# A change to a kernel

A Trainium2 kernel in raw Bass. Each change is traced through the code before it is run; then its result is given, and at the end why.

## The inputs

From the reference program:

~~~python
D_MODEL = 1024
BATCH = 1
SEQ = 256
DEPTH = 2
PLE_DIM = 256
EPS = 1e-6
CHUNK = 64
ROPE_THETA = 10000.0
RET_HEADS = 4
RET_DK = 128
RET_DV = 256
RET_QK = RET_HEADS * RET_DK
RET_V = RET_HEADS * RET_DV
GDN_HEADS = 8
GDN_DK = 128
GDN_DV = 128
GDN_QK = GDN_HEADS * GDN_DK
GDN_V = GDN_HEADS * GDN_DV
GDN_CONV_DIM = 2 * GDN_QK + GDN_V
CONV_WIDTH = 4
D_FF = 2816
N_EXPERTS = 8
TOP_K = 2
D_FF_EXPERT = 1408
N_DENSE = (DEPTH + 1) // 2
N_MOE = DEPTH // 2
OFF_RQ = RET_QK
OFF_RK = OFF_RQ + RET_QK
OFF_RV = OFF_RK + RET_V
OFF_RG = OFF_RV + RET_V
OFF_GQKV = OFF_RG + GDN_CONV_DIM
OFF_GZ = OFF_GQKV + GDN_V
OFF_GA = OFF_GZ + GDN_HEADS
OFF_GB = OFF_GA + GDN_HEADS
OFF_MG_RET = OFF_GB + D_MODEL
D_IN = OFF_MG_RET + D_MODEL
SPLIT_IDX = (OFF_RQ, OFF_RK, OFF_RV, OFF_RG, OFF_GQKV, OFF_GZ, OFF_GA, OFF_GB, OFF_MG_RET)
N_MIXERS = 2
N_A_LAYERS = (DEPTH + 1) // 2
N_B_LAYERS = DEPTH // 2
HG_EXPAND = 128
HG_HEADS = D_MODEL // HG_EXPAND
HG_KDIM = HG_EXPAND
HG_CHUNK = 32
def setup_inputs(seed=0):
    out = dict(first_inputs(seed))
    for name, value in second_inputs(seed + 1).items():
        if name != "x":
            out[name + "_2"] = value
    return out
def setup_inputs(seed=0):
    import zlib
    import numpy as np
    out = dict(_drawn_inputs(seed))
    spreads = {}
    factors = {'norm_ple': 8.0}
    for name, (base, spread) in spreads.items():
        noise = np.random.default_rng([zlib.crc32(name.encode()), seed]).standard_normal(out[name].shape)
        drawn = base * np.exp(spread * noise) if base else spread * noise
        out[name] = jnp.asarray(drawn.astype(out[name].dtype))
    for name, factor in factors.items():
        out[name] = (out[name] * factor).astype(out[name].dtype)
    return out
~~~

## The kernel

This version passes the check below. Parts that the changes do not touch are left out, as marked.

~~~python
from contextlib import ExitStack
import numpy as np
import concourse.bass as bass
from concourse import mybir
F32 = mybir.dt.float32
U32 = mybir.dt.uint32
I32 = mybir.dt.int32
ALU = mybir.AluOpType
ACT = mybir.ActivationFunctionType
AX = mybir.AxisListType.X
P = 128
T = 256
TT = T // P
D = 1024
KT = D // P
DEPTH = 2
# ... lines 17 to 28 left out
R = 6
SLOT = 2048
NEG = -1.0e30
def shape_constants():
    i = np.arange(P)
    f = np.float32
    up = (i[:, None] <= i[None, :]).astype(f)
    sup = (i[:, None] < i[None, :]).astype(f)
    one = np.ones((P, P), f)
    c = {"ident": np.eye(P, dtype=f),
         "mI": np.concatenate([up, one, up], 1), "mS": np.concatenate([sup, one, sup], 1)}
    lg = np.log1p(-np.exp2(-5.0 - np.arange(RET_H)))
    for h in range(RET_H):
        rel = i[None, :] - i[:, None]
        dg = np.where(rel >= 0, np.exp(np.maximum(rel, 0) * lg[h]), 0.0)
        off = np.exp((rel + P) * lg[h])
        c[f"ret{h}"] = (np.concatenate([dg, off, dg], 1) * P ** -0.5).astype(f)
    for n in range(7):
        b = 1 << n
        same = (i[:, None] // (2 * b)) == (i[None, :] // (2 * b))
        c[f"mg{n}"] = (same & ((i[:, None] // b) % 2 == 0) & ((i[None, :] // b) % 2 == 1)).astype(f)
    for n, d in enumerate(DIL):
        diff = i[:, None] - i[None, :]
        dg = (diff >= 0) & (diff % d == 0)
        off = (diff % d == 0) & (((diff + P) // d <= P))
# ... lines 54 to 72 stand in the diff
    return c
def cols(v):
    return v.reshape(-1, P).T
def host_layout(x):
    consts = shape_constants()
    b = {n: consts.pop(n) for n in ("ident", "mI", "mhalf", "eps")}
# ... lines 79 to 81 left out
    b["first"] = np.zeros((P, 0), np.float32)
    b.update(consts)
    for l in range(DEPTH):
# ... lines 85 to 89 left out
        b[f"conv{l}"] = x["conv_w"][l].reshape(4, 24, P).transpose(2, 1, 0).reshape(P, 96)
        b[f"alog{l}"] = np.broadcast_to(x["a_log"][l][None, :], (P, GH))
        b[f"dtb{l}"] = np.broadcast_to(x["dt_bias"][l][None, :], (P, GH))
        b[f"wab{l}"] = x["w_in"][l][:, OFF_GA:OFF_MR].reshape(KT, P, 16).transpose(1, 0, 2).reshape(P, P)
        b[f"pT{l}"] = x["p"][l, 0].T.reshape(2, P, T).transpose(1, 0, 2).reshape(P, 2 * T)
# ... lines 95 to 97 left out
    b["router"] = x["router"][0].reshape(KT, P, EXPERTS).transpose(1, 0, 2).reshape(P, KT * EXPERTS)
# ... lines 99 to 101 left out
def build(nc, columns, ins, out, unit_freed):
    ctx = ExitStack()
    with ctx:
# ... lines 105 to 113 left out
        h = sb("h", [P, KT, T])
        xn = sb("xn", [P, TT, D])
        uT = sb("uT", [P, KT, T])
# ... lines 117 to 119 left out
        def col(name, a=0, b=None):
            o, w = columns[name]
            return small[:, o + a:o + (w if b is None else b)]
# ... lines 123 to 125 left out
        ident, ones = col("ident"), col("mI", P, T)
        triu = col("mI", 0, P)
        triu_ones = col("mI", 0, T)
        eps, mhalf = col("eps"), col("mhalf")
# ... lines 130 to 148 left out
        psum_full = sem("psum_full")
# ... lines 150 to 155 left out
        rope_in, rope_cos, rope_out = sem("rope_in"), sem("rope_cos"), sem("rope_out")
# ... lines 157 to 192 left out
        def slab_list():
            def wide(name, w, k0, n, c0, c):
                slabs.append((name, w[k0:k0 + n * P, c0:c0 + c].rearrange("(k p) c -> p k c", p=P), n, c))
            def linear(name, w, c0, width, kt=KT):
# ... lines 197 to 201 left out
            for l in range(DEPTH):
# ... lines 203 to 211 left out
                linear(f"mggdn{l}", w, OFF_MG, D)
                linear(f"brgdn{l}", ins["w_br_gdn"][l], 0, D)
                linear(f"wo{l}", ins["w_out"][l], 0, D)
                ffn(f"ffn{l}", DENSE_E if l % 2 == 0 else EXPERTS)
                wide(f"ple{l}", ins["w_ple"][l], 0, 2, 0, D)
                linear(f"plg{l}", ins["w_ple_gate"][l], 0, D)
            for l in range(DEPTH):
                if l % 2 == 0:
                    w = ins["hgrn_w_in_2"][0]
                    linear("hq", w, 0, D)
                    linear("hf", w, D, D)
                    linear("hv", w, 2 * D, D)
                    linear("hgt", w, 3 * D, D)
                    linear("ho", ins["hgrn_w_out_2"][0], 0, D)
                else:
                    w = ins["attn_w_in_2"][0]
                    for g in range(3):
                        for j in range(3):
                            linear(f"at{g}{j}", w, (3 * g + j) * D, D)
                    linear("ao", ins["attn_w_out_2"][0], 0, D)
                ffn(f"sffn{l}", DENSE_E)
        slab_list()
        def ffn_weights(name):
# ... lines 235 to 237 left out
            elif name == "ffn1":
# ... lines 239 to 270 left out
        def tick(s_, by=1):
            ticks[id(s_)] = ticks.get(id(s_), 0) + by
            last[0] = (s_, ticks[id(s_)])
            if s_ is psum_full:
                full_at[current[0]] = last[0]
            return s_
        def take_unit(pe, name, slot=None):
            if slot is None:
                slot = next_slot[0] % ring_pairs[0]
                next_slot[0] = slot + 1
            slot_of[name], pair_before[name] = slot, holds.get(slot)
            holds[slot] = current[0] = name
            if pair_before[name] in freed:
                k_, v_ = freed[pair_before[name]]
                pe.wait_ge(by_name[k_], v_)
            return ps[slot]
        def filled(name):
            full_at[name] = last[0]
        def full(eng, name):
            eng.wait_ge(*full_at[name])
            return ps[slot_of[name]]
        def free(name):
            freed_now[name] = (name_of[id(last[0][0])], last[0][1])
# ... lines 294 to 314 left out
        def linear_t(pe, slab, unit, src=uT, first=None, early=False):
            acc = take_unit(pe, unit)
            for half in range(2):
                w = take_slab(pe, slab)
                for m in range(4):
                    mm = linear_t_tile(pe, acc, w, half, m, src, first if m == 0 else None)
                    if early and half == 1 and m == 1:
                        mm.then_inc(tick(psum_full), 1)
# ... lines 323 to 325 left out
        def linear_t_tile(pe, acc, w, half, m, src, first=None):
# ... lines 327 to 333 left out
        def linear_n(pe, slab, unit, src=uT, halves=2):
            acc = take_unit(pe, unit)
# ... lines 336 to 349 left out
        def u_wait(pe, name, k):
            if name in MOD_BEFORE:
                pe.wait_ge(u_shift, KT * list(MOD_BEFORE).index(name) + k + 1)
            else:
                pe.wait_ge(u_ready, KT * U_ORDER.index(name) + k + 1)
# ... lines 355 to 357 left out
        def sq_dve(dve, name, i):
            n, sqb = S_ORDER.index(name), squares(name)
            dve.wait_ge(sq_done, 4 * n + i + 1)
            if i == 0:
                dstep(dve, dve.tensor_tensor(half_sum, flat8(sqb)[:, 0:2 * T], flat8(sqb)[:, 2 * T:4 * T], ALU.add))
                dstep(dve, dve.tensor_tensor(sq_acc, half_sum[:, 0:T], half_sum[:, T:2 * T], ALU.add))
            elif i == 1:
                dstep(dve, dve.tensor_tensor(sq_acc, sq_acc, sqb[:, 4, :], ALU.add))
                dstep(dve, dve.tensor_tensor(sq_acc, sq_acc, sqb[:, 5, :], ALU.add))
            else:
                dve.tensor_tensor(sq_acc, sq_acc, sqb[:, 6, :], ALU.add).then_inc(tick(sq_sum), 1)
        def stat_pe(pe, name):
            n, sqb = S_ORDER.index(name), squares(name)
            acc = take_unit(pe, f"st{name}")
# ... lines 372 to 379 left out
            mm.then_inc(tick(psum_full), 1)
            acc = take_unit(pe, f"rb{name}")
            pe.wait_ge(diag_done, n + 1)
            pe.matmul(acc[:, 0:T], ones, rdiag, start=True, stop=True).then_inc(tick(psum_full), 1)
        def stat_dve(dve, name):
            n = S_ORDER.index(name)
            dve.tensor_scalar(msq, full(dve, f"st{name}")[:, 0:2], 1.0 / D, EPS, ALU.mult, ALU.add).then_inc(tick(ms_done), 1)
# ... lines 387 to 396 left out
        def turn_pe(pe, name, src):
            pe.wait_ge(nat_ready, T_ORDER.index(name) + 1)
            for half in range(2):
                acc = take_unit(pe, f"t{half}{name}")
# ... lines 401 to 404 left out
                mm.then_inc(tick(psum_full), 1)
        def turn_dve(dve, name, dst, gain, shift=None, same=False):
            unit = f"t0{name}"
            acc = full(dve, unit)
            for k in range(4):
                g = gain[:, 0:1] if same else gain[:, k:k + 1]
                if shift is None:
                    i_ = dve.tensor_scalar(dst[:, k, :], acc[:, k * T:(k + 1) * T], g, None, ALU.mult)
                else:
                    i_ = dve.tensor_scalar(dst[:, k, :], acc[:, k * T:(k + 1) * T], g, shift[:, k:k + 1], ALU.mult, ALU.add)
            i_.then_inc(tick(t_ready_lo), 1)
            free(unit)
        def turn_act(act, name, dst, gain, shift=None, same=False):
            unit = f"t1{name}"
            acc = full(act, unit)
            for k in range(4):
                g = gain[:, 0:1] if same else gain[:, 4 + k:5 + k]
                b = 0.0 if shift is None else shift[:, 4 + k:5 + k]
                i_ = act.activation(dst[:, 4 + k, :], acc[:, k * T:(k + 1) * T], ACT.Identity, bias=b, scale=g)
# ... lines 424 to 435 left out
        def shift_act(act, name, shift):
# ... lines 437 to 439 left out
            for k in range(KT):
                act.wait_ge(u_mul, KT * list(MOD_BEFORE).index(name) + k + 1)
                act.activation(uT[:, k, :], uT[:, k, :], ACT.Identity, bias=shift[:, k:k + 1]).then_inc(tick(u_shift), 1)
        def norm_dve(dve, name, gain, shift=None):
            rb = stat_dve(dve, name)
            for k in range(KT):
                i_ = dve.scalar_tensor_tensor(uT[:, k, :], h[:, k, :], gain[:, k:k + 1], rb, ALU.mult, ALU.mult)
                i_.then_inc(tick(u_ready if shift is None else u_mul), 1)
            free(f"rb{name}")
        H_BEFORE = {"ffn0": 1, "ple0": 2, "mix1": 3, "ffn1": 4, "ple1": 5, "final": 6,
                    "smix0": 7, "sffn0": 8, "smix1": 9, "sffn1": 10}
# ... lines 451 to 463 stand in the diff
                act.wait_ge(rope_out, n - 1)
            i_ = act.activation(rope_x[n % 2], acc[:, :], ACT.Copy)
            i_.then_inc(tick(rope_in), 1)
            free(unit)
        def rope_pool(pool, n, dst, cos):
# ... lines 469 to 484 stand in the diff
        o_ret = area(4, 2048).rearrange("p (t d) -> p t d", t=TT)
        o_gdn = area(6, 2048).rearrange("p (t d) -> p t d", t=TT)
        cv = area(8, 6144).rearrange("p (k t) -> p k t", t=T)
        vb = area(14, 2048).rearrange("p (t d) -> p t d", t=TT)
        oT = xn.rearrange("p t d -> p (t d)").rearrange("p (k t) -> p k t", t=T)
        s_ret = [area(16 + k * 0.375, 384) for k in range(2)]
# ... lines 491 to 510 left out
        gbeta = small_tile(32).rearrange("p (n c) -> p n c", c=4)
        RET_ORDER = ["s0", "s1", "o0", "s2", "o1", "s3", "o2", "o3"]
        def mixer_pe(pe, l):
            stat_pe(pe, f"mix{l}")
            for j in range(2):
                linear_t(pe, f"rqk{l}", f"rqk{l}{j}", first=None if j else f"mix{l}")
            if l == 0:
# ... lines 518 to 524 stand in the diff
            pe.wait_ge(ret_v, 2 * l + 2)
            for what in RET_ORDER:
                n = int(what[1])
                acc = take_unit(pe, f"ret{what}{l}")
                if what[0] == "s":
                    q, k = (qk_ret[:, (4 * a + n) * T:(4 * a + n + 1) * T] for a in range(2))
                    pe.matmul(acc[:, 0:T], k[:, 0:P], q, start=True, stop=True)
# ... lines 532 to 539 left out
                mm.then_inc(tick(psum_full), 1)
                if what == "o1":
                    linear_t(pe, f"gqkv{l}", f"gqkv{l}0")
            for j in range(6):
                if j:
                    linear_t(pe, f"gqkv{l}", f"gqkv{l}{j}")
                if j < 2:
                    continue
                pe.wait_ge(sq_out, 4 * l + j - 1)
                acc = take_unit(pe, f"nrm{l}{j - 2}")
# ... lines 550 to 552 left out
                mm.then_inc(tick(psum_full), 1)
            acc = take_unit(pe, f"ab{l}")
            wab = col(f"wab{l}").rearrange("p (k c) -> p k c", c=16)
            for t in range(TT):
                for k in range(KT):
                    mm = pe.matmul(acc[:, t * 16:(t + 1) * 16], uT[:, k, t * P:(t + 1) * P], wab[:, k, :],
                                   start=(k == 0), stop=(k == KT - 1))
            mm.then_inc(tick(psum_full), 1)
# ... lines 561 to 563 left out
            for t in range(TT):
                acc = take_unit(pe, f"v{l}{t}")
                for n in range(GH):
                    mm = pe.transpose(acc[:, n * P:(n + 1) * P], cv[:, 16 + n, t * P:(t + 1) * P], ident)
                mm.then_inc(tick(psum_full), 1)
            pe.wait_ge(g_ready, l + 1)
            acc = take_unit(pe, f"gc{l}")
# ... lines 571 to 574 left out
            mm.then_inc(tick(psum_full), 1)
# ... lines 576 to 590 left out
        def beside_pe(pe, l, i):
# ... lines 592 to 598 left out
            if i % 8 == 0:
                take_unit(pe, unit, 3)
# ... lines 601 to 606 left out
        def solve_pe(pe, l, half):
            def spread(n):
                i = l * GH + n
                pe.wait_ge(ab_bc, i + 1)
                acc = take_unit(pe, f"sp{l}{n}")
# ... lines 612 to 615 left out
                pe.matmul(acc[:, 640:768], b[:, 3, :], ident, start=True, stop=True).then_inc(tick(psum_full), 1)
            def gram(n):
                i = l * GH + n
                pe.wait_ge(kb_out, i + 1)
                acc = take_unit(pe, f"gr{l}{n}")
# ... lines 621 to 624 left out
                pe.matmul(acc[:, 768:896], k[:, P:T], q[:, P:T], start=True, stop=True).then_inc(tick(psum_full), 1)
# ... lines 626 to 639 left out
            acc = take_unit(pe, f"x0{l}{half}")
            for i in range(8):
                mm = pe.transpose(acc[:, i * P:(i + 1) * P], XT[:, i, :], ident)
            mm.then_inc(tick(psum_full), 1)
            for lev in range(1, 7):
                pe.wait_ge(c_out, 7 * s + lev + 1)
                pe.wait_ge(x_out, 13 * s + 2 * lev)
                acc = take_unit(pe, f"m{lev}{l}{half}")
                for i in range(8):
                    mm = pe.matmul(acc[:, i * P:(i + 1) * P], CT[:, i, :], X[:, i, :], start=True, stop=True)
                mm.then_inc(tick(psum_full), 1)
                beside_pe(pe, l, 24 * half + 10 + 2 * lev)
                pe.wait_ge(m_out, 6 * s + lev)
                if lev < 6:
                    acc = take_unit(pe, f"p{lev}{l}{half}")
                    for i in range(8):
                        mm = pe.matmul(acc[:, i * P:(i + 1) * P], XT[:, i, :], MS[:, i, :], start=True, stop=True)
                    mm.then_inc(tick(psum_full), 1)
                acc = take_unit(pe, f"q{lev}{l}{half}")
                for i in range(8):
                    mm = pe.matmul(acc[:, i * P:(i + 1) * P], MS[:, i, :], XT[:, i, :], start=True, stop=True)
                mm.then_inc(tick(psum_full), 1)
                beside_pe(pe, l, 24 * half + 11 + 2 * lev)
            pe.wait_ge(x_out, 13 * s + 13)
            acc = take_unit(pe, f"u1{l}{half}")
# ... lines 665 to 667 left out
            mm.then_inc(tick(psum_full), 1)
            pe.wait_ge(u_out, 2 * s + 1)
            acc = take_unit(pe, f"r{l}{half}")
            for i in range(HALF):
                mm = pe.matmul(acc[:, i * P:(i + 1) * P], AT[:, i, P:T], U1[:, i * P:(i + 1) * P], start=True, stop=True)
            mm.then_inc(tick(psum_full), 1)
            pe.wait_ge(r_out, s + 1)
            acc = take_unit(pe, f"u2{l}{half}")
# ... lines 676 to 678 left out
            mm.then_inc(tick(psum_full), 1)
            pe.wait_ge(u_out, 2 * s + 2)
            acc = take_unit(pe, f"o{l}{half}")
# ... lines 682 to 687 left out
            mm.then_inc(tick(psum_full), 1)
        def mixer_act(act, l):
# ... lines 690 to 704 left out
            for j in range(6):
# ... lines 706 to 710 left out
                if j == 0:
                    act.wait_ge(rope_out, 2 * l + 2)
# ... lines 713 to 716 left out
                w = col(f"conv{l}")
# ... lines 718 to 728 left out
            act.activation(nea, col(f"alog{l}"), ACT.Exp).then_inc(tick(ab_abs), 1)
# ... lines 730 to 740 left out
            turn_act(act, f"oret{l}", oT, col(f"ret_gn{l}"))
# ... lines 742 to 763 left out
            turn_act(act, f"ogdn{l}", oT, col(f"gdn_gn{l}"), same=True)
# ... lines 765 to 786 left out
            free(unit)
            act.activation(root, root, ACT.Exp, scale=-0.5).then_inc(tick(nrm_root), 1)
        def mixer_dve(dve, l):
            if l == 0:
                for i in range(3):
                    sq_dve(dve, "mix0", i)
            norm_dve(dve, f"mix{l}", col(f"norm_mix{l}"))
# ... lines 794 to 800 stand in the diff
                acc = full(dve, unit)
                if what[0] == "s":
                    i_ = dve.tensor_tensor(s_ret[n % 2], acc[:, 0:384], col(f"ret{n}"), ALU.mult)
                    i_.then_inc(tick(ret_s), 1)
                    free(unit)
                    continue
                for t in range(TT):
# ... lines 808 to 812 left out
                for t in range(TT):
                    i_ = dve.tensor_scalar(brs[:, t:t + 1], bag[:, 2 * t + 1:2 * t + 2], EPS, None, ALU.add)
# ... lines 815 to 835 left out
            for j in range(6):
# ... lines 837 to 840 left out
                w = col(f"conv{l}")
                for tap in (2, 1, 0):
                    for a in range(4):
                        c = (4 * j + a) * 4 + tap
                        i_ = dve.scalar_tensor_tensor(cacc[j % 2][:, a, :], cin[j % 2][:, a, tap:tap + T], w[:, c:c + 1],
                                                      cacc[j % 2][:, a, :], ALU.mult, ALU.add)
# ... lines 847 to 853 left out
            dve.tensor_tensor(g2(gx), ga, col(f"dtb{l}").unsqueeze(1).broadcast_to([P, TT, GH]), ALU.add).then_inc(tick(ab_x), 1)
# ... lines 855 to 857 left out
            i_ = dve.scalar_tensor_tensor(gx, gx, 0.0, gab, ALU.max, ALU.add)
            dstep(dve, i_)
            free(f"ab{l}")
            i_ = dve.scalar_tensor_tensor(gbeta[:, :, 0:2].rearrange("p c t -> p t c"), g2(gx), -1.0,
                                     nea.unsqueeze(1).broadcast_to([P, TT, GH]), ALU.mult, ALU.mult)
            i_.then_inc(tick(g_ready), 1)
            dve.wait_ge(g_ready, l + 1)
            for t in range(TT):
                unit = f"v{l}{t}"
                acc = full(dve, unit)
                i_ = dve.tensor_tensor(vb[:, t, :].rearrange("p (n c) -> p n c", c=P), acc[:, :].rearrange("p (n c) -> p n c", c=P),
                                       gbeta[:, :, 2 + t].unsqueeze(2).broadcast_to([P, GH, P]), ALU.mult)
# ... lines 870 to 875 left out
            turn_dve(dve, f"oret{l}", oT, col(f"ret_gn{l}"))
            for half in range(2):
                solve_dve(dve, l, half)
            turn_dve(dve, f"ogdn{l}", oT, col(f"gdn_gn{l}"), same=True)
# ... lines 880 to 882 left out
        def merge_dve(dve, l, br, j):
# ... lines 884 to 894 left out
            else:
                dstep(dve, dve.tensor_tensor(btmp, acc[:, :], gate, ALU.mult))
                free(unit)
                dve.tensor_tensor(m, m, btmp, ALU.add).then_inc(tick(merged_out), 1)
        def add_h(dve, units, following):
            for i, (a, b) in enumerate(PARTS):
# ... lines 901 to 907 left out
                dve.tensor_tensor(hh, hh, acc[:, (a % 4) * T:(a % 4 + b - a) * T], ALU.add).then_inc(tick(h_new), 1)
# ... lines 909 to 913 left out
        def solve_dve(dve, l, half):
# ... lines 915 to 937 left out
            idb = ident.unsqueeze(1).broadcast_to([P, 8, P])
# ... lines 939 to 970 left out
        def head_norm_dve(dve, n, unit, gated, hsqr):
            dve.wait_ge(hn_sq, n + 1)
            dstep(dve, dve.tensor_reduce(hsum[:, 0:8], hsqr.rearrange("p (n c) -> p n c", c=P), AX, ALU.add))
            dve.tensor_scalar(hms[:, 0:8], hsum[:, 0:8], 1.0 / P, EPS, ALU.mult, ALU.add).then_inc(tick(hn_ms), 1)
            dve.wait_ge(hn_rs, n + 1)
            acc = full(dve, unit)
            i_ = dve.tensor_tensor(hsqr.rearrange("p (n c) -> p n c", c=P), acc[:, :].rearrange("p (n c) -> p n c", c=P),
                                   hrs[:, 0:8].unsqueeze(2).broadcast_to([P, 8, P]), ALU.mult)
# ... lines 979 to 985 left out
        def mixer_pool(pool, l):
# ... lines 987 to 989 left out
            for j in range(2):
                rope_pool(pool, 2 * l + j, qk_ret[:, j * 1024:(j + 1) * 1024], col("cos1"))
# ... lines 992 to 995 left out
            for half in range(2):
                s = 2 * l + half
                h0 = half * HALF
                def spread(n):
                    if l * GH + n >= 2:
                        pool.wait_ge(kb_out, l * GH + n - 1)
                    pool.tensor_copy(bc[n % 2], gbeta[:, n, :].unsqueeze(2).broadcast_to([P, 4, P])).then_inc(tick(ab_bc), 1)
                spread(h0)
                for n in range(h0, h0 + HALF):
# ... lines 1005 to 1010 left out
                    pool.tensor_tensor(decI[n % 2], dec[n % 2], col("mI"), ALU.mult).then_inc(tick(dec_mask), 1)
                    pool.tensor_tensor(decS[n % 2], dec[n % 2], col("mS"), ALU.mult).then_inc(tick(dec_mask), 1)
                pool.wait_ge(a_out, 2 * (l * GH + h0 + HALF))
                for lev in range(7):
# ... lines 1015 to 1018 left out
                    m = col(f"mg{lev}").unsqueeze(1).broadcast_to([P, HALF, P])
# ... lines 1020 to 1028 left out
        ADA_C = 6 * D // EXPERTS
        ADA_E = DEPTH * KT // 2
# ... lines 1031 to 1033 left out
        ada_part = [area(9, 6 * D), area(18, 6 * D)]
# ... lines 1035 to 1042 left out
        def ffn_pe(pe, name):
# ... lines 1044 to 1047 left out
            if name == "ffn1":
                u_wait(pe, name, KT - 1)
                acc = take_unit(pe, "router")
                wr = col("router").rearrange("p (k c) -> p k c", c=EXPERTS)
                for t in range(TT):
                    for k in range(KT):
                        mm = pe.matmul(acc[:, t * 8:(t + 1) * 8], uT[:, k, t * P:(t + 1) * P], wr[:, k, :],
                                       start=(k == 0), stop=(k == KT - 1))
                mm.then_inc(tick(psum_full), 1)
                pe.wait_ge(gate_b, 1)
                for q in range(2):
                    acc = take_unit(pe, f"gate{q}")
# ... lines 1060 to 1063 left out
                    mm.then_inc(tick(psum_full), 1)
            bank = [take_unit(pe, f"{name}{w}") for w in ("gate", "up", "y0", "y1")]
# ... lines 1066 to 1069 left out
            with pe.Fori(0, e_count) as e:
# ... lines 1071 to 1093 left out
                def down(g):
# ... lines 1095 to 1097 left out
                    for t0 in range(0, GROUPS[g], 2):
                        k_n = min(2, GROUPS[g] - t0)
                        w = slab(D, k_n)
# ... lines 1101 to 1144 left out
        def ffn_dve(dve, name, gain, shift=None):
# ... lines 1146 to 1161 left out
            with dve.Fori(0, e_count) as e:
                for g in range(3):
# ... lines 1164 to 1167 left out
                    if name == "ffn1":
                        dve.tensor_tensor(raw[:, 0:n], sil[:, 0:n], bank[1][:, 0:n], ALU.mult).then_inc(tick(hid_raw), 1)
                        dve.wait_ge(hid_raw, e * 3 + (g + 1))
                        dve.tensor_tensor(hg, raw[:, 0:n].rearrange("p (a t) -> p a t", t=T),
                                          gateb[:, bass.ds(e, 1), :].broadcast_to([P, GROUPS[g], T]), ALU.mult).then_inc(tick(hid_out), 1)
# ... lines 1173 to 1206 left out
        def ffn_pool(pool, name):
            stat_pool(pool, name)
            if name == "ffn1":
                pool.wait_ge(rt_l, 1)
                pool.tensor_copy(gbc, gates.unsqueeze(2).broadcast_to([P, 16, P])).then_inc(tick(gate_b), 1)
        plb = area(0, 2048)
        plg = area(16, 2048).rearrange("p (k t) -> p k t", t=T)
        def ple_pe(pe, l):
            w = take_slab(pe, f"ple{l}")
            pT = col(f"pT{l}").rearrange("p (k t) -> p k t", t=T)
            for j in range(2):
# ... lines 1218 to 1222 left out
                mm.then_inc(tick(slab_used if j else psum_full), 1)
# ... lines 1224 to 1254 left out
        def ple_dve(dve, l):
# ... lines 1256 to 1260 left out
            for i, (a, b) in enumerate(PARTS):
# ... lines 1262 to 1264 left out
                dve.tensor_tensor(flat8(h)[:, c], flat8(h)[:, c], flat8(plg)[:, c], ALU.add).then_inc(tick(h_new), 1)
# ... lines 1266 to 1278 left out
        def ada_slabs():
            return [(l, a) for a in range(KT // 2) for l in range(DEPTH)]
# ... lines 1281 to 1283 left out
        def ada_sum_dve(dve, e, i):
# ... lines 1285 to 1287 left out
            for k in range(2):
# ... lines 1289 to 1293 left out
                else:
                    i_ = dve.scalar_tensor_tensor(part, w, x, part, ALU.mult, ALU.add)
                i_.then_inc(tick(ada_sum), 1)
        def ada_pe(pe):
            pe.wait_ge(ada_sum, ADA_FREE + 2 * ADA_E * EXPERTS)
            acc = take_unit(pe, "ada")
            for l in range(DEPTH):
                for c in range(6 * KT):
                    mm = pe.matmul(acc[:, l * 6 * KT + c:l * 6 * KT + c + 1], ada_part[l][:, c * P:(c + 1) * P],
                                   ones[:, 0:1], start=True, stop=True)
            mm.then_inc(tick(psum_full), 1)
        def ada_bias_dve(dve):
            acc = full(dve, "ada")
            for l in range(DEPTH):
                i_ = dve.tensor_tensor(col(f"adab{l}"), col(f"adab{l}"), acc[:, l * 6 * KT:(l + 1) * 6 * KT], ALU.add)
            dstep(dve, i_)
            free("ada")
        def ada_dve(dve, l):
            dstep(dve, dve.tensor_copy(mod, col(f"adab{l}")))
            for dst, c, g in ((gmix, 8, 0), (grow, 16, 1), (gmix2, 32, 2), (grow2, 40, 3)):
                i_ = dve.scalar_tensor_tensor(dst, mod[:, c:c + 8], 1.0, col(f"ng{l}{g}"), ALU.add, ALU.mult)
# ... lines 1315 to 1342 left out
        def post_dve(dve, name, following):
# ... lines 1344 to 1347 left out
            for i, (a, b) in enumerate(PARTS):
                c = slice(a * T, b * T)
                dve.wait_ge(y_out, base + i + 1)
                i_ = dve.tensor_tensor(yg[:, a:b, :], yg[:, a:b, :], rb.unsqueeze(1).broadcast_to([P, b - a, T]), ALU.mult)
# ... lines 1352 to 1354 left out
                dve.tensor_tensor(flat8(h)[:, c], flat8(h)[:, c], flat8(yg)[:, c], ALU.add).then_inc(tick(h_new), 1)
# ... lines 1356 to 1373 left out
        def hgrn_pe(pe):
# ... lines 1375 to 1384 left out
            for t in range(TT):
                acc = take_unit(pe, f"kn{t}")
                for n in range(GH):
                    mm = pe.transpose(acc[:, n * P:(n + 1) * P], ke[:, n, t * P:(t + 1) * P], ident)
                mm.then_inc(tick(psum_full), 1)
            for t in range(TT):
                acc = take_unit(pe, f"ha{t}")
# ... lines 1392 to 1394 left out
                mm.then_inc(tick(psum_full), 1)
            pe.wait_ge(hg_nat, 2)
            pe.wait_ge(hg_v, 2)
            def grow_state(c):
                t, r = c // 4, HG_C * (c % 4)
                acc_u = take_unit(pe, f"hu{c}")
# ... lines 1401 to 1403 left out
                mm.then_inc(tick(psum_full), 1)
            for t in range(TT):
                pe.wait_ge(hg_a, t + 1)
                acc = take_unit(pe, f"ho{t}")
# ... lines 1408 to 1410 left out
                for c in range(4 * t, 4 * t + 4):
                    r = HG_C * (c % 4)
                    if c:
# ... lines 1414 to 1418 left out
                        if c % 4 == 3:
                            current[0] = f"ho{t}"
                            mm.then_inc(tick(psum_full), 1)
                    if c % 4 < 3:
                        grow_state(c)
                    elif c < NC - 1:
# ... lines 1425 to 1431 left out
        def hgrn_act(act):
# ... lines 1433 to 1453 left out
            for unit, dst, f_ in (("hv0", hv, ACT.Copy), ("hv1", hv, ACT.Copy), ("hgt0", hg, ACT.Silu), ("hgt1", hg, ACT.Silu)):
                j = int(unit[-1])
                act.activation(dst[:, :, j * 512:(j + 1) * 512], full(act, unit)[:, :].rearrange("p (t c) -> p t c", t=TT), f_).then_inc(tick(hg_v if f_ == ACT.Copy else hg_gt), 1)
# ... lines 1457 to 1465 left out
            turn_act(act, "so0", oT, col("hgng"))
            post_act(act, "spost0", ["wo0", "wo1"], grow)
        def hgrn_dve(dve):
# ... lines 1469 to 1473 left out
            dstep(dve, dve.tensor_scalar(oml, lbs, -1.0, 1.0, ALU.mult, ALU.add))
            flat = lambda x, j: x[:, 4 * j:4 * j + 4, :].rearrange("p a t -> p (a t)")
            dve.memset(aT.rearrange("p t n c -> p (t n c)"), 0.0)
            for j in range(2):
                dve.wait_ge(hg_f, 2 * j + 2)
                for n in range(4 * j, 4 * j + 4):
                    dve.tensor_scalar(hf[:, n, :], hf[:, n, :], oml[:, n:n + 1], lbs[:, n:n + 1], ALU.mult, ALU.add)
                    i_ = dve.tensor_scalar(hk[:, n, :], hk[:, n, :], oml[:, n:n + 1], None, ALU.mult)
                i_.then_inc(tick(hg_ff), 1)
            for j in range(2):
                dve.wait_ge(hg_ln, j + 1)
                for n in range(4 * j, 4 * j + 4):
                    i_ = dve.tensor_tensor_scan(hb[:, n, :], col("reset"), hf[:, n, :], 0.0, ALU.mult, ALU.add)
# ... lines 1487 to 1489 left out
                dve.tensor_tensor(ke[:, 4 * j:4 * j + 4, :].rearrange("p n (c s) -> p (n c) s", s=HG_C),
                                  bj[:, :, HG_C - 1:HG_C].broadcast_to([P, 4 * NC, HG_C]), bj, ALU.subtract).then_inc(tick(hg_b), 1)
# ... lines 1492 to 1500 left out
            for t in range(TT):
                unit = f"ha{t}"
                acc = full(dve, unit)
                m = col("hg").bitcast(U32).unsqueeze(1).broadcast_to([P, GH, P])
                dve.copy_predicated(aT[:, t], m, acc[:, :].rearrange("p (n c) -> p n c", c=P)).then_inc(tick(hg_a), 1)
                free(unit)
            def state(c):
# ... lines 1508 to 1515 left out
                dstep(dve, dve.tensor_tensor(s_tmp, S[c % 2], lasts[:, :, c:c + 1].broadcast_to([P, GH, P]), ALU.mult))
                dve.tensor_tensor(S[(c + 1) % 2], s_tmp, v, ALU.add).then_inc(tick(hg_s), 1)
# ... lines 1518 to 1527 left out
            turn_dve(dve, "so0", oT, col("hgng"))
            post_dve(dve, "spost0", "sffn0")
        PAIRS = GH // 2
        cos2, sin2 = area(24, T), area(24.25, T)
# ... lines 1532 to 1541 left out
        def attention_order():
            lin = []
            for g in range(3):
                chunks = [("lin", g, j) for j in range(6)]
                seq = [chunks[0]]
                for j in range(1, 5):
                    seq += [chunks[j], ("rope", g, j - 1)]
# ... lines 1549 to 1561 left out
        ROPE0 = 2 * DEPTH
        def chunk_dst(g, j):
            return (aq, aq, ak, ak)[j][g][:, 4 * (j % 2):4 * (j % 2) + 4, :].rearrange("p a t -> p (a t)")
        def attn_pe(pe):
            stat_pe(pe, "smix1")
            for what, g, j in AT_SEQ:
                i = g * PAIRS + j
                if what == "lin":
                    if j < 4:
# ... lines 1571 to 1578 stand in the diff
                    for n in range(2):
                        q, k = aq[g][:, 2 * j + n, :], ak[g][:, 2 * j + n, :]
                        pe.matmul(acc[:, n * 512:n * 512 + P], q[:, 0:P], k[:, 0:P], start=True, stop=True)
                        mm = pe.matmul(acc[:, n * 512 + P:n * 512 + 384], q[:, P:T], k, start=True, stop=True)
                    mm.then_inc(tick(psum_full), 1)
                elif what == "t":
                    pe.wait_ge(at_p, i + 1)
                    acc = take_unit(pe, f"aw{g}{j}")
# ... lines 1587 to 1589 left out
                    mm.then_inc(tick(psum_full), 1)
                else:
                    pe.wait_ge(at_t, i + 1)
                    pe.wait_ge(at_v, 2 * g + 2)
                    acc = take_unit(pe, f"ao{g}{j}")
# ... lines 1595 to 1601 left out
                    mm.then_inc(tick(psum_full), 1)
# ... lines 1603 to 1608 left out
        def attn_act(act):
# ... lines 1610 to 1612 left out
            act.activation(sin2, sin2, ACT.Sin).then_inc(tick(tab_sin), 1)
            act.activation(cos2, cos2, ACT.Sin).then_inc(tick(rope_tab), 1)
            for what, g, j in AT_SEQ:
                i = g * PAIRS + j
                if what == "lin":
                    if j < 4:
                        rope_act(act, ROPE0 + 4 * g + j, f"al{g}{j}")
# ... lines 1620 to 1625 left out
                elif what == "s":
# ... lines 1627 to 1633 left out
                elif what == "t":
# ... lines 1635 to 1645 left out
        C3 = 2 * np.pi - C1 - C2
        PI_IN = 3.1415925
        def attn_dve(dve):
# ... lines 1649 to 1651 left out
            dstep(dve, dve.tensor_scalar(ang, ang, col("freq2"), None, ALU.mult))
            dstep(dve, dve.tensor_scalar(kf, ang, 1.0 / (2 * np.pi), 12582912.0, ALU.mult, ALU.add))
            dstep(dve, dve.tensor_scalar(kf, kf, 12582912.0, None, ALU.subtract))
            for c in (C1, C2, C3):
                dstep(dve, dve.scalar_tensor_tensor(ang, kf, -c, ang, ALU.mult, ALU.add))
            dstep(dve, dve.tensor_scalar(sin2, ang, PI_IN, -PI_IN, ALU.min, ALU.max))
            dstep(dve, dve.tensor_scalar(cos2, sin2, float(np.pi / 2), None, ALU.add))
            dstep(dve, dve.tensor_scalar(kf, cos2, float(np.pi), -2 * np.pi, ALU.is_gt, ALU.mult))
            dstep(dve, dve.tensor_tensor(cos2, cos2, kf, ALU.add))
            dve.tensor_scalar(cos2, cos2, PI_IN, -PI_IN, ALU.min, ALU.max).then_inc(tick(at_part), 1)
            dve.wait_ge(rope_tab, 1)
# ... lines 1663 to 1669 stand in the diff
                    if g * PAIRS + j >= 2:
                        dve.wait_ge(at_t, g * PAIRS + j - 1)
                    v = ss[j % 2]
                    m = col(f"at{g}").unsqueeze(1).broadcast_to([P, 2, 384])
                    i_ = dve.scalar_tensor_tensor(v, acc[:, :].rearrange("p (n c) -> p n c", n=2)[:, :, 0:384], P ** -0.5, m, ALU.mult, ALU.add)
                    dstep(dve, i_)
# ... lines 1676 to 1680 left out
                elif what == "o":
# ... lines 1682 to 1687 left out
                    dst = ao[g][:, :, j * 256:(j + 1) * 256].rearrange("p t (n c) -> p t n c", c=P)
                    dve.tensor_tensor(dst, src, w4(rz[:, c:c + 4]).broadcast_to([P, TT, 2, P]), ALU.mult).then_inc(tick(at_o), 1)
# ... lines 1690 to 1695 left out
            dve.tensor_tensor(g3(wg), g3(lse), mx3.unsqueeze(1).broadcast_to([P, 3, 16]), ALU.subtract).then_inc(tick(at_part), 1)
            dve.wait_ge(at_lse, 2)
            dstep(dve, dve.tensor_tensor(wsum, wg[:, 0:16], wg[:, 16:32], ALU.add))
            dstep(dve, dve.tensor_tensor(wsum, wsum, wg[:, 32:48], ALU.add))
            dstep(dve, dve.reciprocal(wsum, wsum))
            dstep(dve, dve.tensor_tensor(g3(wg), g3(wg), wsum.unsqueeze(1).broadcast_to([P, 3, 16]), ALU.mult))
            for g in range(3):
                o = ao[g].rearrange("p t (n c) -> p t n c", c=P)
                i_ = dve.tensor_tensor(o, o, w4(wg[:, g * 16:(g + 1) * 16]).broadcast_to([P, TT, GH, P]), ALU.mult)
            dstep(dve, i_)
            dstep(dve, dve.tensor_tensor(ao[0], ao[0], ao[1], ALU.add))
            dve.tensor_tensor(ao[0], ao[0], ao[2], ALU.add).then_inc(tick(nat_ready), 1)
# ... lines 1708 to 1729 left out
        def _(act):
# ... lines 1731 to 1744 left out
            act.activation(cond, col("cond"), ACT.Silu).then_inc(tick(cond_out), 1)
# ... lines 1746 to 1749 left out
        def _(dve):
            def stages():
                for l in range(DEPTH):
                    yield lambda: mixer_dve(dve, l)
                    yield lambda: ffn_dve(dve, f"ffn{l}", col(f"norm_ffn{l}"))
# ... lines 1755 to 1764 left out
            dve.tensor_tensor(lbs, col("hglb"), col("hglb"), ALU.subtract).then_inc(tick(hg_lb), 1)
            run(stages())
        @block.gpsimd
        def _(pool):
# ... lines 1769 to 1781 left out
            def attn_pool(pool):
                stat_pool(pool, "smix1")
                pool.wait_ge(rope_tab, 1)
                for what, g, j in AT_SEQ:
                    if what == "rope":
                        if g == 2 and j % 2 == 0:
                            pool.wait_ge(at_s, PAIRS)
                        rope_pool(pool, ROPE0 + 4 * g + j, chunk_dst(g, j), cos2)
# ... lines 1790 to 1793 left out
        def _(sp):
            sp.dma_start(flat8(h), ins["x"]).then_inc(x_in, 16)
            n = 0
            for name, src, kt, c in slabs[:slab_n[0]]:
                if src is not None:
                    if n >= R:
                        sp.wait_ge(slab_used, n - R + 1)
                    dst = ring[:, n % R, 0:kt * c].rearrange("p (k c) -> p k c", c=c)
                    sp.dma_start(dst, src).then_inc(slab_in[n % R], 16)
                    n += 1
                    continue
                gate, up, down = ffn_weights(name)
                with sp.Fori(0, kt) as e:
                    for j, (what, a, b) in enumerate(ffn_slabs()):
                        sp.wait_ge(slab_used, e * PER_E + (n + j - R + 1))
                        slot = (n + j) % R
                        if what == "d":
                            dst = ring[:, slot, 0:b * D].rearrange("p (k c) -> p k c", c=D)
                            src = down(e, a * P, b * P).rearrange("a (k p) c -> p (a k) c", p=P)
                        else:
                            w = GROUPS[a] * P
                            dst = ring[:, slot, 0:4 * w].rearrange("p (k c) -> p k c", c=w)
                            src = (gate if what == "g" else up)(e, b * 512, sum(GROUPS[:a]) * P, w)
                            src = src.rearrange("a (k p) c -> p (a k) c", p=P)
                        sp.dma_start(dst, src).then_inc(slab_in[slot], 16)
# ... lines 1819 to 1829 left out
_BIG = ["x", "w_in", "w_br_ret", "w_br_gdn", "w_out", "w_ple", "w_ple_gate", "ffn_w_gate", "ffn_w_up", "ffn_w_down",
        "exp_w_gate", "exp_w_up", "exp_w_down", "ada_w_2", "hgrn_w_in_2", "hgrn_w_out_2", "attn_w_in_2", "attn_w_out_2",
        "ffn_w_in_2", "ffn_w_out_2"]
def layout(inputs):
    x = {k: np.asarray(v) for k, v in inputs.items()}
    blocks = host_layout(x)
    columns, at = {}, 0
    for k, v in blocks.items():
        columns[k] = (at, v.shape[1])
        at += v.shape[1]
# ... lines 1840 to 1845 stand in the diff
    import concourse.bacc as bacc
    from concourse.bass_utils import run_bass_kernel_spmd
    arrays, columns = layout(inputs)
    def write(nc, freed):
        ins = {k: nc.dram_tensor(f"in_{k}", a.shape, mybir.dt.from_np(a.dtype), kind="ExternalInput").ap()
               for k, a in arrays.items()}
        out = nc.dram_tensor("out_h", (P, KT * T), F32, kind="ExternalOutput").ap()
# ... lines 1853 to 1857 left out
    r = run_bass_kernel_spmd(nc, [{f"in_{k}": a for k, a in arrays.items()}], core_ids=[0])
    return r.results[0]["out_h"].reshape(P, KT, T).transpose(2, 1, 0).reshape(1, T, D)
~~~

## The check

Each version is built for the chip and then run in the instruction-level simulator with its race detector on. The run must end, and the outputs must be finite and agree with the reference within bounds. A version can fail by a data race, a semaphore race, a deadlock, NaN or inf, wrong values, a read of memory that it has not written, or a refusal by the build. The simulator fills memory that was never written with NaN and refuses most reads of bytes that still belong to an earlier tile.

## Change 1, to the kernel above

~~~diff
--- before.py
+++ after.py
@@ -54,19 +54,15 @@
         c[f"at{n}"] = np.where(np.concatenate([dg, off, dg], 1), 0.0, NEG).astype(f)
     c["hg"] = ((i[:, None] <= i[None, :]) & (i[:, None] // HG_C == i[None, :] // HG_C)).astype(f)
     c["reset"] = np.tile((np.arange(T) % HG_C != 0).astype(f), (P, 1))
-    for name, half in (("rot1", 64), ("rot2", 16)):
-        m = np.zeros((P, P), f)
-        for k in range(half):
-            m[k + half, k] = -1.0
-            m[k, k + half] = 1.0
-        c[name] = m
     half = 64
     fr = (np.float32(10000.0) ** (-np.arange(half, dtype=f) / np.float32(half))).astype(f)
     ang = (np.arange(T, dtype=f)[None, :] * fr[:, None]).astype(f).astype(np.float64)
     ang = np.concatenate([ang, ang], 0)
     c["cos1"], c["sin1"] = np.cos(ang).astype(f), np.sin(ang).astype(f)
+    c["sin1"][half:] *= -1.0
     fr = (np.float32(500000.0) ** (-np.arange(0, 32, 2, dtype=f) / np.float32(32))).astype(f)
-    c["freq2"] = np.concatenate([fr, fr, np.zeros(96, f)])[:, None]
+    c["freq2"] = np.zeros((P, 1), f)
+    c["freq2"][0:16, 0], c["freq2"][32:48, 0] = fr, -fr
     c["eps"] = np.full((P, 1), EPS, f)
     c["mhalf"] = np.full((P, 16), -0.5, f)
     c["halfpi"] = np.full((P, 1), np.pi / 2, f)
@@ -451,13 +447,6 @@
         MOD_BEFORE = {"smix0": 1, "sffn0": 1, "smix1": 2, "sffn1": 2}
         rope_x = [area(24 - 4 - k, 1024) for k in range(2)]
         rope_tmp = area(22, 1024)
-        def rope_pe(pe, n, unit, rot):
-            pe.wait_ge(rope_in, n + 1)
-            acc = take_unit(pe, unit)
-            for j in range(2):
-                mm = pe.matmul(acc[:, j * 512:(j + 1) * 512], rot, rope_x[n % 2][:, j * 512:(j + 1) * 512],
-                               start=True, stop=True)
-            mm.then_inc(tick(psum_full), 1)
         def rope_act(act, n, unit):
             acc = full(act, unit)
             if n >= 2:
@@ -469,16 +458,18 @@
             pool.wait_ge(rope_in, n + 1)
             pool.tensor_tensor(dst.rearrange("p (a t) -> p a t", a=4), rope_x[n % 2].rearrange("p (a t) -> p a t", a=4),
                                cos.unsqueeze(1).broadcast_to([P, 4, T]), ALU.mult).then_inc(tick(rope_cos), 1)
-        def rope_dve(dve, n, unit, dst, sin):
-            acc = full(dve, unit)
+        def rope_dve(dve, n, dst, sin, half):
+            dve.wait_ge(rope_in, n + 1)
             if n:
                 dve.wait_ge(rope_out, n)
-            i_ = dve.tensor_tensor(rope_tmp.rearrange("p (a t) -> p a t", a=4), acc[:, :].rearrange("p (a t) -> p a t", a=4),
-                                   sin.unsqueeze(1).broadcast_to([P, 4, T]), ALU.mult)
+            for a in (0, half):
+                b = half - a
+                i_ = dve.tensor_tensor(rope_tmp[a:a + half].rearrange("p (a t) -> p a t", a=4),
+                                       rope_x[n % 2][b:b + half].rearrange("p (a t) -> p a t", a=4),
+                                       sin[b:b + half].unsqueeze(1).broadcast_to([half, 4, T]), ALU.mult)
             dstep(dve, i_)
-            free(unit)
             dve.wait_ge(rope_cos, n + 1)
-            dve.tensor_tensor(dst, dst, rope_tmp, ALU.add).then_inc(tick(rope_out), 1)
+            dve.tensor_tensor(dst[0:2 * half], dst[0:2 * half], rope_tmp[0:2 * half], ALU.add).then_inc(tick(rope_out), 1)
         qk_ret = area(0, 2048)
         v_ret = area(2, 2048).rearrange("p (t d) -> p t d", t=TT)
         merged = area(2, 2048).rearrange("p (k t) -> p k t", t=T)
@@ -518,7 +509,6 @@
                 pe.wait_ge(rest_in, 16)
             for j in range(2):
                 linear_n(pe, f"rv{l}", f"rv{l}{j}")
-                rope_pe(pe, 2 * l + j, f"rope{l}{j}", col("rot1"))
             for j in range(2):
                 linear_n(pe, f"rg{l}", f"rg{l}{j}")
             pe.wait_ge(rope_out, 2 * l + 2)
@@ -794,7 +784,7 @@
             if l == 0:
                 dve.wait_ge(rest_in, 16)
             for j in range(2):
-                rope_dve(dve, 2 * l + j, f"rope{l}{j}", qk_ret[:, j * 1024:(j + 1) * 1024], col("sin1"))
+                rope_dve(dve, 2 * l + j, qk_ret[:, j * 1024:(j + 1) * 1024], col("sin1"), 64)
             for what in RET_ORDER:
                 n = int(what[1])
                 unit = f"ret{what}{l}"
@@ -1571,8 +1561,6 @@
                         linear_t(pe, f"at{g}{j // 2}", f"al{g}{j}", first="smix1" if g == 0 and j == 0 else None)
                     else:
                         linear_n(pe, f"at{g}{j // 2}", f"al{g}{j}")
-                elif what == "rope":
-                    rope_pe(pe, ROPE0 + 4 * g + j, f"ar{g}{j}", col("rot2"))
                 elif what == "s":
                     pe.wait_ge(rope_out, ROPE0 + 4 * g + 4)
                     acc = take_unit(pe, f"as{g}{j}")
@@ -1663,7 +1651,7 @@
             w4 = lambda x: x.rearrange("p (n t) -> p t n", t=TT).unsqueeze(3)
             for what, g, j in AT_SEQ:
                 if what == "rope":
-                    rope_dve(dve, ROPE0 + 4 * g + j, f"ar{g}{j}", chunk_dst(g, j), sin2)
+                    rope_dve(dve, ROPE0 + 4 * g + j, chunk_dst(g, j), sin2, 32)
                 elif what == "s":
                     unit = f"as{g}{j}"
                     acc = full(dve, unit)
@@ -1840,6 +1828,9 @@
     arrays = {k: np.ascontiguousarray(x[k]) for k in _BIG}
     arrays["x"] = np.ascontiguousarray(x["x"][0].T.reshape(KT, P, T).transpose(1, 0, 2).reshape(P, KT * T))
     arrays["small"] = np.ascontiguousarray(np.concatenate(list(blocks.values()), 1))
+    lane = np.concatenate([np.arange(16), np.arange(32, 48), np.arange(16, 32), np.arange(48, P)])
+    w = x["attn_w_in_2"].reshape(1, D, 3, 3, KT, P)
+    arrays["attn_w_in_2"] = np.ascontiguousarray(np.concatenate([w[:, :, :, 0:2][..., lane], w[:, :, :, 2:3]], 3).reshape(1, D, 9 * D))
     arrays["pos"] = np.ascontiguousarray(np.broadcast_to(x["positions_2"], (P, T)))
     return arrays, columns
 def kernel(**inputs):
~~~

### Trace

1. Hunks in diff order.
- `shape_constants`: drops blocks `rot1`, `rot2` (256 columns of `small`); negates `sin1` rows 64 to 127; `freq2` now holds `fr` in rows 0:16, `-fr` in rows 32:48, zero elsewhere.
- `rope_pe` removed: one PSUM unit, one `psum_full` tick and one PE wait on `rope_in` per rope.
- `rope_dve`: waits `rope_in`, reads `rope_x` and `sin` in two partition halves, writes `rope_tmp` at swapped partitions, adds only rows 0:2*half.
- `mixer_pe`, `mixer_dve`: the `rope{l}{j}` calls go; half is 64.
- `attn_pe`, `attn_dve`: the `ar{g}{j}` calls go; half is 32.
- `layout`: q and k columns of `attn_w_in_2` permuted by `lane` in every head.

2. Retention rotation. The old matrix has `m[k + half, k] = -1.0` and `m[k, k + half] = 1.0`, so the matmul gave out[k] = -x[k+64] and out[k+64] = x[k], each times the sine of its own row. New trip a=0: b=64, tmp[0:64] = x[64:128]*sin1[64:128], where sin1 is negated; the two angle halves are equal through `np.concatenate([ang, ang], 0)`. Row 5 gives -x[69]*sin(5). Trip a=64: b=0, tmp[64:128] = x[0:64]*sin1[0:64], positive. Row 69 gives x[5]*sin(5). Both agree, and the final add covers 0:128.

3. Attention rotation: does the permutation match half 32? `lane` has 16+16+16+80 = 128 entries. New rows 0:16 hold old 0:16, rows 16:32 old 32:48, rows 32:48 old 16:32, rows 48:128 themselves. Old pairs (k, k+16) become (k, k+32). Trip a=0 gives rows 0:16 = x[32:48]*sin(-angle), which is the old negative term. Rows 16:32 use sin rows 48:64, frequency 0, hence zero. Trip a=32: rows 32:48 = x[0:16]*sin(+angle); rows 48:64 use sin rows 16:32, zero. The signs and pairs are correct.

4. Can a negative frequency break the table? `kf` rounds ang/2π with the 12582912 constant, for either sign. `sin2` is clamped to ±`PI_IN`. `cos2` is `sin2` + π/2, lowered by 2π only above π; a negative angle stays above -π/2. Cosine is even, so rows 32:48 get the proper cosine. Zero rows give sin(π/2) = 1, within table error. Rows 64:128 of `dst` get only Pool's product with a cosine of 1, and the skipped add would have added zero. Closed.

5. Host permutation. The slab for (g, j) starts at `(3 * g + j) * D`, so reshape `(1, D, 3, 3, KT, P)` is input, group, kind, head, lane. `[:, :, :, 0:2][..., lane]` is (1,D,3,2,8,128), concatenated on axis 3 with v of (1,D,3,1,8,128), then reshaped to 9*D. V is untouched. Scores contract over the 128 lanes of q and k, both permuted alike, so the dot product is preserved. `attn_w_out_2` sees v lanes only. No printed line applies another per-lane operand to aq or ak.

6. Operand legality. In trip a=0 with half 32, both inputs start at partition 32 and the output at 0; in the other trip inputs start at 0 and the output at 32. For half 64 the starts are 64 and 0. The two SBUF inputs always share a quadrant, so the hang condition in the Trainium skill's VectorE page, which needs two inputs starting in different quadrants, is never met. A differing output quadrant only makes an instruction held there, a matter of timing. Ranges 32:64 and 64:128 stay within the tile. Shapes are [half,4,T] on all three operands, and the add's inputs both start at 0.

7. Does DVE read `rope_x` before it is written, or ACT overwrite it early? ACT does `i_.then_inc(tick(rope_in), 1)` after writing `rope_x[n % 2]`; DVE does `dve.wait_ge(rope_in, n + 1)`. For n=0 it waits for 1, for n=4 (first attention rope) 5, for n=15 16. ACT before writing n=2 waits `rope_out` >= 1, which DVE raises at the end of rope 0, after its two reads; for n=15 it waits 14, the end of rope 13, the same buffer. The end of rope 0 also follows `rope_cos` >= 1, so Pool's read is covered. The removed PE reader needs no cover.

8. Is `rope_tmp` ordered? The two multiplies write disjoint rows; `dstep` sits on the second. VectorE's queue is strict FIFO, and `rope_cos` is also waited before the add. The FIFO alone would not protect a read of a just-written tile, as the same skill page warns, but the `dstep` is on the newest writer, and a wait on that later instruction covers the older one too. The rewrite at n waits `rope_out` >= n, so the prior add is done. The body of `dstep` is left out.

9. Lost ordering: DVE formerly waited for the rope matmul. Does `rope_tmp` now start too early over an earlier PE reader of area 22? `rope_in` comes after ACT's `full(act, unit)` on the linear unit, whose PE work follows all earlier PE work in program order. Only the intervening linear_n work is lost, and it reads `uT` and the slab ring. PE's score work keeps `pe.wait_ge(rope_out, 2 * l + 2)` and `ROPE0 + 4 * g + 4`, reaching 8, 12, 16, so both writers of `dst` are complete.

10. PSUM slots. Removed units shift the ring. Old order rqk0, rqk1, rv0, rope0, rv1, rope1, rg0, rg1, s0; new rqk0, rqk1, rv0, rv1, rg0, rg1, s0. Taking four slots, s0 now follows rv0, s1 rv1, o0 rg0, s2 rg1. Each predecessor is consumed before anything that depends on the new unit. `take_unit` recomputes `pair_before`, and `full_at` records fresh `psum_full` values, so no old constant survives in these lines. In attention the consumers follow `AT_SEQ`, so a predecessor is consumed from earlier work alone. The ring change around `take_unit(pe, unit, 3)` is partly left out; the printed lines show no dependence on phase.

11. Constants. `sin1` is read after `dve.wait_ge(rest_in, 16)`, and `sin2` after `dve.wait_ge(rope_tab, 1)`. No printed use of `rot1` or `rot2` remains, and column offsets come from the dictionary in `layout`.

12. Weighing: arithmetic, ordering and operand rules close. The riskiest new access is DVE's shifted read of `rope_x`, closed by `dve.wait_ge(rope_in, n + 1)` on one side and `act.wait_ge(rope_out, n - 1)` on the other. The residue is whether the slot phase moves in the omitted solve lines. The forecast is a pass.

Verdict before the run: it passes the check (chance of passing: 87 in 100).

### Result

The version deadlocked.

~~~text
DeadlockException: Deadlock detected!
simulate(): machine quiescent with 11 timeline(s) still parked — deadlock:
  Core 0: PE waits for ACT, ACT waits for PE.
  The program has branches, so an instruction said to be still to come may never run.
  Core 0: PE is stuck at I-4886 (EventSemaphore, just before kernel.py:1587): at_t (Sem191) is 0 and must be >= 1. ACT I-6934 (Activation, kernel.py:1624) would add 1, but comes 19 instructions after I-6908, where ACT is stuck; 11 more instructions would add to it.
  Core 0: ACT is stuck at I-6908 (EventSemaphore, just before kernel.py:454): slab_used (Sem110) is 346 and must be >= 348. PE I-4910 (Matmult, kernel.py:326) would add 1, but comes 23 instructions after I-4886, where PE is stuck; 53 more instructions would add to it.
  Core 0: SP is stuck at I-10117 (DMACopy, kernel.py:1790): slab_used (Sem110) is 346 and must be >= 347. PE I-4910 (Matmult, kernel.py:326) would add 1, but comes 23 instructions after I-4886, where PE is stuck; 53 more instructions would add to it.
  Core 0: DVE is 
~~~

## Trying a fix

PE waits for `at_t` >= 1; ACT waits for `slab_used` >= 348 while it is 346, just before the copy in `rope_act`. The adds still to come on PE, 1 + 53, equal 18 slabs of one likely `sffn1` loop body, 4 of `ao` and 32 of the 36 attention slabs. So PE has used four, for `al00` and `al01`, and ACT waits for `al02`. In `attention_order` the entry between is `("rope", g, j - 1)`. The change deleted PE's `elif what == "rope":`, so that entry drops into the closing `else:`, the branch for "o", and waits for a transpose whose scores do not exist yet. PE must skip "rope" entries: naming "o" there does so without restoring the matmul. The printed DVE, Pool and ACT chains name their kinds. The message is cut at DVE.

~~~diff
--- before.py
+++ after.py
@@ -1577,5 +1577,5 @@
                             mm = pe.transpose(acc[:, n * 512 + b * P:n * 512 + (b + 1) * P], ss[j % 2][:, n, b * P:(b + 1) * P], ident)
                     mm.then_inc(tick(psum_full), 1)
-                else:
+                elif what == "o":
                     pe.wait_ge(at_t, i + 1)
                     pe.wait_ge(at_v, 2 * g + 2)
~~~

PE now passes over each "rope" entry and goes on to `al02`, so ACT gets its 348 and the "o" branch runs only once per pair, as before the change. No spurious `ao` unit is taken, so slots and `full_at` follow the real units. What remains is a fault hidden behind the deadlock: the shifted operands with half 32, the permuted columns and the moved slots in attention have not yet run in full. The trace's arithmetic for them holds, so a pass is likely. Chance of passing: 85 in 100.

The patched version passed the check.

The pass confirms that the cycle came from PE's handling of "rope" entries; the patched version was not run on a chip. The patch cures the fault: the false wait is no longer emitted, no order is added, and nothing of the change is given up. The cause's split of the 54 remaining adds into 18, 4 and 32 guesses at the left-out slab lines, though `rope_act` waiting for `al02` needs no such split.

## Why change 1 failed

A bare `else:` takes every item that no earlier arm names. Before the change, `elif what == "rope":` in `attn_pe` kept the rope items of `AT_SEQ` away from PE's output stage; deleting the arm with its call removed that protection, though the list still yields the items. An item without work on an engine must not reach an arm that emits work there, and the output stage has to be reached by "o" alone.

By the code, the cycle lies in the emitted waits, and the Trainium skill's page on debugging hangs lists unsatisfiable semaphore waits as a cause, so a chip would hang too; not run.

The trace in hindsight. Step 1 records for `attn_pe` and `attn_dve` that "the `ar{g}{j}` calls go". That is loose for DVE, where the `rope_dve` calls stay, lose the unit argument and gain `half`; the same holds for `mixer_dve`. In `attn_pe` the diff also removes the test for "rope", and no step traced what PE does with such an item afterwards.

Running the first three items of `AT_SEQ` by hand through PE's remaining arms would have reached a wait on `at_t` ahead of any "s" or "t" work.

Step 9 is false where it says "Only the intervening linear_n work is lost": in attention `chunks[1]`, which precedes the first rope item, is a `linear_t`, and in the mixer so is the work for `rqk{l}1`, which stood between `rqk{l}0` and the first rope matmul. Its values 8, 12 and 16 are the right arithmetic, but PE did not reach these waits, which are those of the attention scores, with the fault in place.

Step 10 is false where it closes attention on `AT_SEQ`, since PE would also take `ao{g}{j}` units at rope items. Step 12 is false where it says that ordering closes, and its forecast of a pass was wrong. It named the slot phase as the residue, which the message does not implicate and with which the patched version passes. The rotation and permutation arithmetic in steps 2 to 5 agrees with the printed code, and the patched version's outputs stayed within the bounds.

To carry over. When a change deletes an arm of an `if`/`elif` chain that ends in a bare `else:`, check whether the driving list still yields that item, and walk it through the remaining arms on each engine that loops over the list.
